# A change to a kernel

A Trainium2 kernel in raw Bass. Each change is traced through the code before it is run; then its result is given, and at the end why.

## The inputs

From the reference program:

~~~python
D_MODEL = 1024
BATCH = 1
SEQ = 256
DEPTH = 1
DEC_BATCH = 8
DEC_SEQ = 16
PAST_LEN = 256
CHUNK = 64
Q_BLOCK = 128
N_MEM = 256
H_MLA = 8
Q_LORA = 256
KV_LORA = 128
NOPE_DIM = 64
ROPE_DIM = 32
V_DIM = 64
ROPE_THETA = 10000.0
MLA_SCALE = (NOPE_DIM + ROPE_DIM) ** -0.5
H_FOX = 8
HD_FOX = 64
FOX_SCALE = HD_FOX ** -0.5
FORGET_BIAS_INIT = 3.0
H_MEM = 4
HD_MEM = 128
MEM_SCALE = HD_MEM ** -0.5
N_BRANCH = 3
N_EXPERTS = 64
TOP_K = 8
N_GROUPS = 8
TOPK_GROUPS = 4
D_EXPERT = 256
D_SHARED = 256
ROUTED_SCALE = 2.5
ALPHA = (2 * DEPTH) ** 0.25
BETA = (8 * DEPTH) ** -0.25
NORM_EPS = 1e-5
NEG_INF = -1e30
IN_WIDTHS = (Q_LORA, KV_LORA, ROPE_DIM, H_FOX * HD_FOX, H_FOX * HD_FOX, H_FOX * HD_FOX, H_FOX,
             H_MEM * HD_MEM, N_BRANCH * D_MODEL)
D_IN = sum(IN_WIDTHS)
kernel_name = "hybrid_mla_fox_memory_moe_stream_step"
~~~

The reference program's inputs, by name, type and shape:

~~~text
x_prompt: float32 [1, 256, 1024]
x_sample: float32 [8, 16, 1024]
mem_prompt: float32 [1, 256, 1024]
cache_mla_latent: float32 [1, 8, 256, 128]
cache_mla_krope: float32 [1, 8, 256, 32]
cache_fox_k: float32 [1, 8, 256, 8, 64]
cache_fox_v: float32 [1, 8, 256, 8, 64]
cache_fox_logf: float32 [1, 8, 256, 8]
cache_mem_k: float32 [1, 8, 256, 4, 128]
cache_mem_v: float32 [1, 8, 256, 4, 128]
ln1_g: float32 [1, 1024]
ln1_b: float32 [1, 1024]
w_in: float32 [1, 1024, 5544]
b_f: float32 [1, 8]
q_norm_g: float32 [1, 256]
w_q_up: float32 [1, 256, 768]
kv_norm_g: float32 [1, 128]
w_kv_up: float32 [1, 128, 1024]
w_mem_k: float32 [1, 1024, 512]
w_mem_v: float32 [1, 1024, 512]
w_br_mla: float32 [1, 512, 1024]
w_br_fox: float32 [1, 512, 1024]
w_br_mem: float32 [1, 512, 1024]
w_out: float32 [1, 1024, 1024]
ln2_g: float32 [1, 1024]
ln2_b: float32 [1, 1024]
w_router: float32 [1, 1024, 64]
router_bias: float32 [1, 64]
w_e_gate: float32 [1, 64, 1024, 256]
w_e_up: float32 [1, 64, 1024, 256]
w_e_down: float32 [1, 64, 256, 1024]
w_s_gate: float32 [1, 1024, 256]
w_s_up: float32 [1, 1024, 256]
w_s_down: float32 [1, 256, 1024]
~~~

## The kernel

This version passes the check below. Parts that the changes do not touch are left out, as marked.

~~~python
from contextlib import ExitStack
import numpy as np
import concourse.bass as bass
from concourse import mybir
F32 = mybir.dt.float32
I32 = mybir.dt.int32
ALU = mybir.AluOpType
ACT = mybir.ActivationFunctionType
AX = mybir.AxisListType.X
P = 128
D = 1024
KD = D // P
SEQ, NB, NQ, PAST, NMEM = 256, 8, 16, 256, 256
TT = 3
T = TT * P
H, HM = 8, 4
QL, KVL, RD, ND = 256, 128, 32, 64
CHUNK = 64
E, TOPK, NG, TG = 64, 8, 8, 4
FE = 256
CAP = 64
PAIRS = E // 2
CHUNK_CAP = 32
MORE = 92
# ... lines 25 to 31 stand in the diff
MLA_SCALE = float(96 ** -0.5)
FOX_SCALE = 0.125
MEM_SCALE = float(128 ** -0.5)
# ... lines 35 to 38 left out
    _o += _w
CST = {}
# ... lines 41 to 47 stand in the diff
NMASK = T + H * 256 + NB * P
MR = RD + 8
# ... lines 50 to 56 stand in the diff
    keys[0, 64:128] = keys[1, 192:256] = NEG
    keys[:, 256:] = np.where(np.arange(P)[None, :] // NQ == np.arange(8)[:, None], 0.0, NEG)
    prompt = np.zeros((8, H, 256), np.float32)
# ... lines 60 to 66 stand in the diff
    s = np.arange(P)[:, None]
    t = np.arange(P)[None, :]
    put("ident", np.eye(P))
    put("tri", s <= t)
# ... lines 71 to 80 left out
    pos = np.concatenate([np.arange(SEQ), PAST + np.arange(P) % NQ]).astype(np.float32)
# ... lines 82 to 86 left out
    oh = np.zeros((40, 8))
    oh[0:8] = np.eye(8)
    oh[32:40] = np.eye(8)
    put("oh", oh)
    put("eps", np.full((P, 1), EPS))
# ... lines 92 to 97 stand in the diff
    for h in range(H):
        for q in range(2):
            u.append(("mla", "p", h, q, P, (q + 1) * P))
    for h in range(H):
# ... lines 102 to 109 left out
def w_units():
    w = []
    def both(name, col, n):
# ... lines 113 to 129 left out
def plan():
    U = units()
# ... lines 132 to 221 left out
def build(nc, a, outs):
    U = units()
# ... lines 224 to 250 left out
    with ExitStack() as ctx:
        def region(name, cols):
            return ctx.enter_context(nc.sbuf_tensor(name, [P, cols], F32))
        def sem(name):
            return ctx.enter_context(nc.semaphore(name))
# ... lines 256 to 258 left out
            def take(self, *shape):
                n = int(np.prod(shape))
                v = self.reg[:, self.at:self.at + n]
                self.at += n
                assert self.at <= self.cols, (self.at, self.cols)
                if len(shape) == 2:
                    v = v.rearrange("p (a b) -> p a b", b=shape[1])
                if len(shape) == 3:
                    v = v.rearrange("p (a b c) -> p a b c", b=shape[1], c=shape[2])
                return v
# ... lines 269 to 274 left out
        R_Y = region("merge", y_cols)
        R_W = region("weight_ring", w_cols)
# ... lines 277 to 282 stand in the diff
            return cst[0:rows, o:o + w]
        ident = cc("ident")
        rope_t = cc("rope").rearrange("p (j c) -> p j c", j=TT)
        wring = R_W[:, :].rearrange("p (s k n) -> p s k n", s=NW, k=4)
# ... lines 287 to 362 left out
        N = Space(R_Y, y_cols)
        w_rt = R_O[:, 3072:3584].rearrange("p (k e) -> p k e", k=KD)
        rb_b = R_O[:, 4352:4416]
        sc, sel, masked, rep, mask, tmp3 = (N.take(TT, E) for _ in range(6))
        g8 = N.take(24, 8)
        gs, gm = N.take(24), N.take(24)
        TGP = R_W[:, 6144:6144 + TT * COLS * 3].rearrange("p (j x) -> p j x", j=TT)
# ... lines 370 to 380 stand in the diff
        empty = N.take(1)
        XO = Space(R_O, o_cols)
        onehot = [XO.take(TT, 2, CAP) for _ in range(2)]
        after_onehot = XO.at
# ... lines 385 to 398 left out
        ew_down = [v[:, 4096:6144].rearrange("p (m n) -> p m n", m=2) for v in ew]
# ... lines 400 to 405 stand in the diff
        free = {r: sem(f"{r}_free") for r in "PSTV"}
# ... lines 407 to 418 left out
        dve_step = sem("dve_step")
# ... lines 420 to 446 left out
        flag_ready = sem("flag_ready")
# ... lines 448 to 453 left out
        idx_ready = sem("idx_ready")
# ... lines 455 to 457 left out
        column_copied = sem("column_copied")
# ... lines 459 to 474 left out
        tokens_loaded = sem("tokens_loaded")
# ... lines 476 to 487 stand in the diff
            "br_mla": a["w_br_mla"][0], "br_fox": a["w_br_fox"][0], "br_mem": a["w_br_mem"][0], "out": a["w_out"][0],
# ... lines 489 to 493 left out
        def if_more(eng):
            eng.wait_ge(flag_ready, 1)
            n = eng.value_load(table[0:1, MORE:MORE + 1], min_val=0, max_val=MORE)
            return eng.If(n > 4)
        def strips(q, quad):
            return [(h * CHUNK_CAP, CHUNK_CAP, h) for h in range(4)] if quad else [(h * CAP, CAP, 2 * q + h) for h in range(2)]
        tiles = [ps["V"][0], ps["V"][1], ps["S"][1]]
# ... lines 501 to 517 left out
        def _(sp):
            def load_pair(n, q, experts):
# ... lines 520 to 522 left out
                for h, e in enumerate(experts):
                    sp.dma_start(ew_gate[2 * q + h], w_eg[bass.ds(e, 1)].rearrange("e (p k) f -> p (e k) f", p=P)).then_inc(gate_loaded[q], 16)
                if later:
                    sp.wait_ge(up_done, n - 1)
                for h, e in enumerate(experts):
                    sp.dma_start(ew_up[2 * q + h], w_eu[bass.ds(e, 1)].rearrange("e (p k) f -> p (e k) f", p=P)).then_inc(up_loaded2[q], 16)
                if later:
                    sp.wait_ge(down_done, 2 * n - 2)
                for h, e in enumerate(experts):
                    sp.dma_start(ew_down[2 * q + h], w_ed[bass.ds(e, 1)].rearrange("e (p m) n -> p (e m) n", p=P)).then_inc(down_loaded[q], 16)
            def load_chunks(j):
# ... lines 534 to 538 left out
                sp.wait_ge(gate_done, PAIRS + j)
                for h in range(4):
                    sp.dma_start(ew_gate[h], w_eg[bass.ds(e[h], 1)].rearrange("e (p k) f -> p (e k) f", p=P)).then_inc(gate_loaded[h // 2], 16)
                sp.wait_ge(up_done, PAIRS + j)
                for h in range(4):
                    sp.dma_start(ew_up[h], w_eu[bass.ds(e[h], 1)].rearrange("e (p k) f -> p (e k) f", p=P)).then_inc(up_loaded2[h // 2], 16)
                sp.wait_ge(down_done, 2 * (PAIRS + j))
                for h in range(4):
                    sp.dma_start(ew_down[h], w_ed[bass.ds(e[h], 1)].rearrange("e (p m) n -> p (e m) n", p=P)).then_inc(down_loaded[h // 2], 16)
# ... lines 548 to 550 left out
            sp.dma_start(ident, a["consts"][:, 0:P]).then_inc(ident_loaded, 16)
# ... lines 552 to 555 left out
            sp.dma_start(cst[:, P:NCST], a["consts"][:, P:NCST]).then_inc(cst_loaded, 16)
# ... lines 557 to 559 left out
            for dst, at, n in ((krT[RD:MR, :], m0, T), (qrP.rearrange("p h c -> p (h c)")[RD:MR, :], m0 + T, H * 256),
                               (qrS.rearrange("p b c -> p (b c)")[RD:MR, :], m0 + T + H * 256, NB * P)):
                sp.dma_start(dst, a["consts"][0:8, at:at + n]).then_inc(masks_loaded, 16)
            for t, v, n in ((gq_b, "q_norm_g", 256), (gkv_b, "kv_norm_g", 128), (b_f_b, "b_f", 8)):
                sp.dma_start(t, a[v].to_broadcast([P, n])).then_inc(vec_loaded, 16)
            sp.dma_start(w_kv, a["w_kv_up"][0]).then_inc(up_loaded, 16)
# ... lines 566 to 571 stand in the diff
                w_load(sp, n)
            def wait_unit(kind, b, ring):
                n = next(i for i, u in enumerate(U) if u[:3] == (kind, "s", b))
# ... lines 575 to 597 left out
            for n in range(first_of["br"], len(WU)):
                w_load(sp, n)
                if n == 36:
                    sp.wait_ge(done["V"], done_at("V", "b", *MERGE[-1]))
                    sp.dma_start(w_rt, rowblocks(a["w_router"][0], 0, KD, 0, E)).then_inc(router_loaded, 16)
                    sp.dma_start(rb_b, a["router_bias"].to_broadcast([P, E])).then_inc(router_loaded, 16)
                if n in (32, 35):
                    load_pair((32, 35).index(n), (32, 35).index(n), [2 * (32, 35).index(n), 2 * (32, 35).index(n) + 1])
                if n == 29:
                    sp.wait_ge(done["V"], done_at("V", "b", 0, 0, 0))
                    sp.dma_start(lngb[:, 0:D], a["ln1_g"].to_broadcast([P, D])).then_inc(ln_loaded, 16)
# ... lines 609 to 614 left out
            sp.dma_start(tokens, a["consts"][:, NCST:NCST + T]).then_inc(tokens_loaded, 16)
# ... lines 616 to 618 left out
            sp.wait_ge(flag_ready, 1)
# ... lines 620 to 638 left out
        def _(pool):
# ... lines 640 to 650 left out
            pool.wait_ge(free["P"], done_at("P", "mv", 1))
# ... lines 652 to 660 stand in the diff
            pool.wait_ge(xg_cleared, 1)
            def gather(n, q):
                pool.wait_ge(idx_ready, n + 1)
                if not isinstance(n, int) or n >= 2:
                    pool.wait_ge(xg_turned, 2 * n - 2)
                pool.sem_inc(gathers_started, 1)
                pool.indirect_dma_start(xg[q], None, x1_dram, bass.IndirectOffsetOnAxis(ap=idx[:, q:q + 1], axis=0),
                                        bounds_check=T - 1, oob_is_err=False).then_inc(xg_loaded[q], 16)
# ... lines 669 to 671 left out
            nc.gpsimd.memset(xg[1], 0.0).then_inc(xg_cleared, 1)
# ... lines 673 to 679 stand in the diff
                gather(n, n % 2)
            pool.wait_ge(xg_loaded[0], 16 * (FIXED // 2 + 1))
            pool.wait_ge(xg_loaded[1], 16 * (FIXED // 2))
            with if_more(pool):
# ... lines 684 to 688 left out
                pool.wait_ge(xg_loaded[0], 16 * (LAST // 2 + 2))
                pool.wait_ge(xg_loaded[1], 16 * (LAST // 2 + 2))
        @block.tensor
        def _(pe):
# ... lines 693 to 705 left out
            def tok_major(st, first, src, j, w):
                out = bank(st)
                for k in range(KD):
                    if k % 4 == 0:
                        slot = w_wait(first + k // 4)
# ... lines 711 to 719 left out
            def scores(n):
                kind, g, i, q, rows, keys = U[n]
# ... lines 722 to 755 left out
            def values(n):
                kind, g, i, q, rows, keys = U[n]
# ... lines 758 to 791 left out
            def gate_products(n, k0):
# ... lines 793 to 796 left out
                for k in (k0, k0 + 1):
# ... lines 798 to 805 stand in the diff
                              start=(j == 0), stop=(j == TT - 1))
                last.then_inc(slots_done, 1)
            def more_chunks(k):
                if k == 0:
                    pe.wait_ge(mask_ready, 1)
                    for j in range(TT):
                        last = mm(ps["S"][1][0:E, 0:1], mask[:, j, :], cc("ones")[:, 0:1], start=(j == 0), stop=(j == TT - 1))
# ... lines 813 to 822 stand in the diff
                st = ("P", "sh", m)
                out = bank(st) if first else ps["P"][pos_in[st] % 2]
                if first:
# ... lines 826 to 836 left out
            for st in PLAN:
                ring, key = st[0], st[1:]
                if ring == "T":
                    if key[0] == "x":
                        _, j, half = key
# ... lines 842 to 846 left out
                    elif key[0] == "mem":
                        _, j, half = key
# ... lines 849 to 867 left out
                    elif key[0] == "qr":
                        _, j, half = key
# ... lines 870 to 972 left out
                elif ring == "V":
# ... lines 974 to 1010 left out
                    elif key[0] == "out":
                        _, j, half = key
# ... lines 1013 to 1042 left out
                    elif key[0] == "shd":
                        _, j, half = key
# ... lines 1045 to 1051 left out
            def turn(n, q, count):
# ... lines 1053 to 1055 left out
                xv = xg[q].rearrange("c (d k) -> c k d", k=KD)
                for half in range(2):
# ... lines 1058 to 1064 stand in the diff
                        pe.wait_ge(sems[c], at)
                    for k in range(KD):
                        for r, wide, h in strips(q, quad):
                            last = mm(bank[r:r + wide, 0:256], xgT[q][:, k, r:r + wide], w[h][:, k, :], start=(k == 0), stop=(k == KD - 1))
                    last.then_inc(finished, 1)
# ... lines 1070 to 1076 stand in the diff
                pe.wait_ge(yo_ready, 2 * n + 2)
                pe.wait_ge(back_ready, n + 1)
                for k in range(6):
                    if k >= 2:
                        pe.wait_ge(added, 6 * n + 4 + k)
                    mm(tiles[k % 3][:, :], back[1 - q][:, (k // 2) * P:(k // 2 + 1) * P], yo[1 - q][:, (k % 2) * 512:(k % 2 + 1) * 512],
# ... lines 1083 to 1089 stand in the diff
                    pe.wait_ge(added, 6 * n + 10 + half)
                    for m in range(2):
                        for r, wide, h in strips(q, quad):
                            last = mm(ps["V"][half][r:r + wide, :], hidT[:, m, r:r + wide],
                                      ew_down[h][:, m, half * 512:(half + 1) * 512], start=(m == 0), stop=(m == 1))
                    last.then_inc(down_done, 1)
            pe.wait_ge(free["T"], count["T"])
            turn(0, 0, 1)
            pe.wait_ge(idx_ready, 2)
# ... lines 1099 to 1119 stand in the diff
                    pe.wait_ge(last_added, k - 2)
                mm(tiles[k % 3][:, :], back[0][:, (k // 2) * P:(k // 2 + 1) * P], yo[0][:, (k % 2) * 512:(k % 2 + 1) * 512],
                   start=True, stop=True).then_inc(last_summed, 1)
        @block.scalar
        def _(act):
            chain = [0]
            def link(ins):
                chain[0] += 1
                ins.then_inc(act_step, 1)
                act.wait_ge(act_step, chain[0])
# ... lines 1130 to 1143 left out
            eps = cc("eps")
            for st in PLAN:
# ... lines 1146 to 1222 left out
                elif ring == "ln1stats":
                    j = key[0]
                    act.wait_ge(lnv_ready, j + 1)
                    fn(rst[:, j:j + 1], rt[:, 0, 2 * j + 1:2 * j + 2], ACT.Sqrt, bias=eps).then_inc(rstd1_ready, 1)
# ... lines 1227 to 1229 left out
            def pair(n, q):
                act.wait_ge(gate_done, n + 1)
                fn(sil, ps["P"][0][:, 0:256], ACT.Silu).then_inc(silu_ready, 1)
                act.wait_ge(back_ready, n + 2)
                for half in range(2):
                    act.wait_ge(down_done, 2 * n + half + 1)
                    fn(yo[q][:, half * 512:(half + 1) * 512], ps["V"][half][:, :], ACT.Copy, scale=now_info[:, q, 1:2])\
                        .then_inc(yo_ready, 1)
# ... lines 1238 to 1242 left out
            act.wait_ge(yo_ready, 2 * FIXED + 2)
            with if_more(act):
# ... lines 1245 to 1247 left out
                act.wait_ge(yo_ready, 2 * LAST + 2)
            act.sem_inc(pairs_over, 1)
            for j in range(TT):
                act.wait_ge(lnv_ready, TT + j + 1)
                fn(rst[:, j:j + 1], rt[:, 0, 2 * j + 1:2 * j + 2], ACT.Sqrt, bias=eps).then_inc(rstd1_ready, 1)
# ... lines 1253 to 1264 stand in the diff
                link(V.tensor_tensor(t[1], a2, sin, ALU.mult))
                link(V.tensor_tensor(out[..., 0:16], t[0], t[1], ALU.subtract))
                link(V.tensor_tensor(t[0], a1, sin, ALU.mult))
                link(V.tensor_tensor(t[1], a2, cos, ALU.mult))
                link(V.tensor_tensor(out[..., 16:32], t[0], t[1], ALU.add))
            def prep(n):
                kind, g, i, q, rows, keys = U[n]
# ... lines 1272 to 1274 left out
                if n >= 3:
                    dve.wait_ge(done["S"], n - 2)
# ... lines 1277 to 1279 left out
                    link(V.tensor_scalar(LH[i % 2], FX, cc("oh")[:, i:i + 1], None, ALU.mult))
                if g == "s" and kind == "fox":
                    ts = slice(256 + NQ * i, 256 + NQ * (i + 1))
                    fx = FX[:, NQ * i:NQ * (i + 1)].unsqueeze(1).to_broadcast([P, H, NQ])
                    oh = cc("stack")[:, H * i:H * (i + 1)].unsqueeze(2).to_broadcast([P, H, NQ])
# ... lines 1285 to 1297 left out
            def norm_apply(j, base, ready):
                xv = x_sb[:, j, :]
                dve.wait_ge(lnv_ready, base + j + 1)
                link(V.scalar_tensor_tensor(xv, xv, rt[:, 0, 2 * j:2 * j + 1], lngb[:, 0:D], ALU.subtract, ALU.mult))
                dve.wait_ge(rstd1_ready, base + j + 1)
# ... lines 1303 to 1309 stand in the diff
                link(V.tensor_tensor(sel, sc, rb_b.unsqueeze(1).to_broadcast([P, TT, E]), ALU.add))
                for j in range(TT):
                    for g in range(NG):
                        ins = V.max(g8[:, j * NG + g, :], sel[:, j, g * 8:(g + 1) * 8])
# ... lines 1314 to 1319 left out
                for j in range(TT):
                    V.tensor_tensor(more[j], gk[j], gi[j], ALU.is_gt)
                    ins = V.tensor_tensor(same[j], gk[j], gi[j], ALU.is_equal)
                link(ins)
                link(V.tensor_tensor(rep, rep, cc("before").unsqueeze(1).to_broadcast([P, TT, E]), ALU.mult))
                link(V.tensor_tensor(masked, masked, rep, ALU.add))
                for j in range(TT):
                    ins = V.tensor_reduce(gm[:, j * 8:(j + 1) * 8], more[j], AX, ALU.add)
# ... lines 1328 to 1331 left out
                for j in range(TT):
                    ins = V.tensor_tensor(grouped[j], sel[:, j, :].rearrange("p (g c) -> p g c", g=8), keep[j], ALU.mult)
                link(ins)
                link(V.tensor_scalar(gm, gm, 1.0, 1e30, ALU.subtract, ALU.mult))
                for j in range(TT):
                    ins = V.tensor_tensor(grouped[j], grouped[j], keep[j], ALU.add)
                link(ins)
                for j in range(TT):
                    ins = V.max(t8[:, j, :], masked[:, j, :])
                link(ins)
                for j in range(TT):
                    ins = V.match_replace(rep[:, j, :], t8[:, j, :], masked[:, j, :], -3e38)
                link(ins)
                V.tensor_tensor(mask, rep, masked, ALU.not_equal).then_inc(mask_ready, 1)
                dve.wait_ge(mask_ready, 1)
                link(V.tensor_tensor(rep, sc, mask, ALU.mult))
# ... lines 1348 to 1402 stand in the diff
                dve.wait_ge(info_ready, n + 1)
                V.tensor_copy(idx[:, par:par + 1], fresh[:, 0:1]).then_inc(idx_ready, 1)
                ins = V.tensor_copy(info[:, bass.ds(n, 1), :].rearrange("p o c -> p (o c)"), fresh)
                if kept:
                    link(ins)
            for st in PLAN:
                ring, key = st[0], st[1:]
                if ring == "T":
# ... lines 1411 to 1413 left out
                    if key[0] in ("x", "mem", "x1"):
                        dst = {"x": xT, "mem": memT, "x1": xT}[key[0]]
                        _, j, half = key
# ... lines 1417 to 1424 left out
                    elif key[0] == "qr":
                        _, j, half = key
# ... lines 1427 to 1442 left out
                    elif key[0] in ("cfk", "cmk"):
                        _, b, t = key
# ... lines 1445 to 1449 left out
                    elif key[0] == "o":
                        kind, g, i, q, rows, keys = U[key[1]]
# ... lines 1452 to 1525 left out
                    V.tensor_reduce(mx[0:rows, n:n + 1], ps["S"][n % 2][0:rows, 0:nk * P], AX, ALU.max, negate=True)\
# ... lines 1527 to 1531 left out
                    dve.sem_inc(free["S"], 1)
# ... lines 1533 to 1538 left out
                elif ring == "V":
# ... lines 1540 to 1594 left out
                    elif key[0] == "out":
                        _, j, half = key
# ... lines 1597 to 1606 left out
                    elif key[0] == "flag":
                        link(V.tensor_reduce(wsum[0:1, 0:1], src[0:1, 0:P], AX, ALU.max))
                        V.tensor_copy(flag_i[0:1, 0:1], wsum[0:1, 0:1]).then_inc(flag_ready, 1)
                        last = V.tensor_copy(wsum[0:1, 1:2], wsum[0:1, 0:1])
                    elif key[0] == "shd":
                        _, j, half = key
# ... lines 1613 to 1638 left out
                elif ring == "shact":
                    dve.wait_ge(free["P"], done_at("P", "sh", 3))
                    V.tensor_tensor(sh_sil, sh_sil, sh_up, ALU.mult).then_inc(hidden_ready, 1)
            def take_turned(n, par):
# ... lines 1643 to 1649 stand in the diff
                if turned:
                    take_turned(n + 1, 1 - q)
                dve.wait_ge(hid_turned, n + 1)
                V.tensor_copy(hidT.rearrange("p m c -> p (m c)"), ps["S"][0][:, 0:256]).then_inc(hidT_ready, 1)
                for k in range(6):
                    dve.wait_ge(summed, 6 * n + k + 1)
                    add_tile(k).then_inc(added, 1)
# ... lines 1657 to 1668 stand in the diff
            dve.sem_inc(added, 6)
            dve.wait_ge(tokens_loaded, 16)
# ... lines 1671 to 1699 stand in the diff
                    dve.wait_ge(last_summed, k + 1)
# ... lines 1701 to 1717 left out
def kernel(**inputs):
# ... lines 1719 to 1722 left out
    for name in _INS:
        v = np.ascontiguousarray(inputs[name])
# ... lines 1725 to 1731 stand in the diff
    return tuple(r.results[0][n] for n, _ in _OUTS)
~~~

## The check

Each version is built for the chip and then run in the instruction-level simulator with its race detector on. The run must end, and the outputs must be finite and agree with the reference within bounds. A version can fail by a data race, a semaphore race, a deadlock, NaN or inf, wrong values, a read of memory that it has not written, or a refusal by the build. The simulator fills memory that was never written with NaN and refuses most reads of bytes that still belong to an earlier tile.

## Change 1, to the kernel above

~~~diff
--- before.py
+++ after.py
@@ -25,7 +25,9 @@
 FIXED = PAIRS + 1
 LAST = PAIRS + MORE // 4
 EARLY = PAIRS // 2 - 2
-COLS = E + MORE + 16
+LISTED = 5
+COLS = 2 * LISTED
+STEPS = LAST + 4
 ALPHA = 2.0 ** 0.25
 EPS = 1e-5
 NEG = -1e30
@@ -41,7 +43,7 @@
 _c = 0
 for _n, _w in (("ident", 128), ("tri", 128), ("ones", 256), ("blk", 128), ("strict", 128), ("causal", 128),
                ("wfox", 240), ("stack", 64), ("rope", 96), ("iota", MORE), ("tok", 3),
-               ("oh", 8), ("eps", 1), ("unused", 1), ("chunks", 10), ("before", 64)):
+               ("oh", 8), ("eps", 1), ("unused", 1), ("chunks", 10), ("before", 64), ("keys", 64)):
     CST[_n] = (_c, _w)
     _c += _w
 NCST = _c
@@ -50,7 +52,8 @@
 GATES = 24
 MERGE = [(cb, br, m) for cb in range(2) for br in range(3) for m in range(4)]
 def constants():
-    c = np.zeros((P, NCST + T + NMASK), np.float32)
+    c = np.zeros((P, NCST + T + NMASK + 2 * STEPS), np.float32)
+    c[:, NCST + T + NMASK:] = np.tile(np.array([4096.0, 0.0]), (P, STEPS))
     c[:, NCST:NCST + T] = np.arange(T)
     masks = c[0:8, NCST + T:]
     keys = np.zeros((8, T), np.float32)
@@ -60,7 +63,7 @@
     prompt[0, :, 0:64] = prompt[1, :, 128:192] = 1.0
     masks[:, 0:T] = keys
     masks[:, T:T + H * 256] = prompt.reshape(8, H * 256)
-    masks[:, T + H * 256:] = np.repeat(np.eye(8), P, axis=1)
+    masks[:, T + H * 256:NMASK] = np.repeat(np.eye(8), P, axis=1)
     def put(name, a):
         o, w = CST[name]
         c[:a.shape[0], o:o + w] = a
@@ -92,6 +95,8 @@
     put("unused", 4096 + s)
     put("chunks", np.broadcast_to(CAP + CHUNK_CAP * np.arange(10), (P, 10)))
     put("before", np.broadcast_to((np.arange(8)[None, :] < np.arange(8)[:, None]).reshape(1, 64), (P, 64)))
+    e = np.arange(E)
+    put("keys", np.broadcast_to(STEPS * CAP * (e % 2) + e // 2 + 1 - STEPS, (P, E)))
     return c
 def units():
     u = []
@@ -277,6 +282,7 @@
         R_A = region("arena", a_cols)
         R_M = region("small", m_cols)
         idx = ctx.enter_context(nc.sbuf_tensor("idx", [P, 8], I32))
+        row_idx = ctx.enter_context(nc.sbuf_tensor("row_idx", [P, TT * TOPK], I32))
         table = ctx.enter_context(nc.sbuf_tensor("table", [1, 96], I32))
         def cc(name, rows=P):
             o, w = CST[name]
@@ -370,11 +376,16 @@
         tgp = TGP.rearrange("p j (e c) -> p j e c", c=3)
         t8 = N.take(TT, TOPK)
         wsum = N.take(TT)
-        counts, chunks, first, more_n = (N.take(1) for _ in range(4))
+        counts, chunks, first = (N.take(1) for _ in range(3))
         over = N.take(10)
-        offs = N.take(MORE)
-        since, is_in, begun, shift = (N.take(MORE) for _ in range(4))
-        pcol = [N.take(TT, 12) for _ in range(2)]
+        since, is_in, begun = (N.take(MORE) for _ in range(3))
+        pcol = [N.take(TT, 6) for _ in range(2)]
+        weight, dest, far, place = (N.take(TT, E) for _ in range(4))
+        chunks_of = N.take(E)
+        far_base = N.take(E)
+        key8, weight8 = N.take(TT, TOPK), N.take(TT, TOPK)
+        chosen = R_W[:, 6400:6912].rearrange("p (k e) -> p k e", k=TOPK)
+        entries = N.take(TT * TOPK, 2)
         info = N.take(LAST + 4, 2)
         now_info = N.take(2, 2)
         fresh = N.take(2)
@@ -400,6 +411,7 @@
         sh_gate, sh_upw = (R_W[:, i * 2048:(i + 1) * 2048].rearrange("p (k f) -> p k f", k=KD) for i in range(2))
         sh_down = R_W[:, 4096:6144].rearrange("p (m n) -> p m n", m=2)
         gates_dram = nc.dram_tensor("gates", (GATES, P, T), F32, kind="Internal").ap()
+        rows_dram = nc.dram_tensor("slot_rows", (P * STEPS, 2), F32, kind="Internal").ap()
         x1_dram = nc.dram_tensor("x1_rows", (T, D), F32, kind="Internal").ap()
         ps = {r: [ctx.enter_context(nc.psum_tensor(f"ps_{r}{i}", [P, 512], F32)) for i in range(2)] for r in "PSTV"}
         done = {r: sem(f"{r}_done") for r in "PSTV"}
@@ -476,12 +488,14 @@
         counts_copied = sem("counts_copied")
         chunks_ready = sem("chunks_ready")
         chunks_done = sem("chunks_done")
-        tgp_cleared = sem("tgp_cleared")
+        rows_cleared = sem("rows_cleared")
+        rows_ready = sem("rows_ready")
+        rows_stored = sem("rows_stored")
+        rows_loaded = sem("rows_loaded")
         begun_ready = sem("begun_ready")
         pairs_over = sem("pairs_over")
         last_summed = sem("last_summed")
         last_added = sem("last_added")
-        more_step = sem("more_step")
         out_ready = sem("out_ready")
         d_of = {
             "lat": a["w_in"][0], "in": a["w_in"][0], "mem_k": a["w_mem_k"][0], "mem_v": a["w_mem_v"][0],
@@ -566,6 +580,7 @@
             sp.dma_start(w_q, rowblocks(a["w_q_up"][0], 0, 2, 0, 768)).then_inc(up_loaded, 16)
             for j in range(2):
                 sp.dma_start(mem_sb[:, j, :], a["mem_prompt"][0, j * P:(j + 1) * P]).then_inc(mem_loaded[j], 16)
+            sp.dma_start(rows_dram.rearrange("(p s) c -> p (s c)", p=P), a["consts"][:, NCST + T + NMASK:]).then_inc(rows_cleared, 16)
             for n in range(4, 14):
                 w_load(sp, n)
             for n in range(14, 14 + NW):
@@ -652,9 +667,6 @@
             pool.dma_start(flat_out("p_mem_v", 2), mv_tok).then_inc(stored, 16)
             pool.wait_ge(stored, 16 * PROJ_STORES)
             pool.wait_ge(done["V"], done_at("V", "out", TT - 1, 1))
-            nc.gpsimd.memset(TGP, 0.0).then_inc(tgp_cleared, 1)
-            pool.wait_ge(tgp_cleared, 1)
-            nc.gpsimd.memset(tgp[:, :, :, 2], -1.0).then_inc(tgp_cleared, 1)
             nc.gpsimd.memset(xg[0], 0.0).then_inc(xg_cleared, 1)
             nc.gpsimd.memset(back[1], 0.0).then_inc(back_ready, 1)
             pool.wait_ge(x1_stored, 16)
@@ -673,7 +685,19 @@
             pool.wait_ge(xg_cleared, 2)
             gather(1, 1)
             gather(2, 0)
-            with pool.Fori(0, EARLY) as i:
+            gather(3, 1)
+            gather(4, 0)
+            pool.wait_ge(rows_cleared, 16)
+            pool.wait_ge(rows_ready, 2)
+            for n in range(TT * TOPK):
+                if n >= 4:
+                    pool.wait_ge(rows_stored, 16 * (n - 3))
+                pool.indirect_dma_start(rows_dram, bass.IndirectOffsetOnAxis(ap=row_idx[:, n:n + 1], axis=0), entries[:, n, :], None,
+                                        bounds_check=P * STEPS - 1, oob_is_err=False).then_inc(rows_stored, 16)
+            pool.wait_ge(rows_stored, 16 * TT * TOPK)
+            pool.dma_start(info[:, LISTED:STEPS, :].rearrange("p s c -> p (s c)"),
+                           rows_dram.rearrange("(p s) c -> p (s c)", p=P)[:, 2 * LISTED:2 * STEPS]).then_inc(rows_loaded, 16)
+            with pool.Fori(1, EARLY) as i:
                 for q in range(2):
                     gather(i * 2 + q + 3, 1 - q)
             for n in range(2 * EARLY + 3, FIXED):
@@ -798,8 +822,8 @@
                     last = mm(out[:, 0:T], slot[:, k % 4, m * P:(m + 1) * P], xT[:, k, :], start=(k == 0), stop=(k == KD - 1))
                 if k0 == KD - 2:
                     last.then_inc(done["P"], 1)
-            def slot_tokens(n, par, quad=False):
-                w = 12 if quad else 6
+            def slot_tokens(n, par):
+                w = 6
                 pe.wait_ge(onehot_built, n + 1)
                 for j in range(TT):
                     last = mm(ps["S"][0][:, 0:w], onehot[par][:, j].rearrange("p h c -> p (h c)"), pcol[par][:, j, 0:w],
@@ -813,10 +837,10 @@
                     last.then_inc(chunks_done, 1)
                 elif k == 1:
                     pe.wait_ge(chunks_ready, 1)
-                    mm(ps["S"][1][0:E, 0:1], cc("strict")[0:E, 0:E], chunks[0:E, :], start=True, stop=True).then_inc(chunks_done, 1)
+                    mm(ps["S"][1][0:E, 0:1], cc("strict")[0:E, 0:E], chunks[0:E, :], start=True, stop=True)
+                    mm(ps["S"][1][:, P:P + E], cc("ones")[0:E, 0:P], chunks_of[0:E, :], start=True, stop=True).then_inc(chunks_done, 1)
                 else:
                     pe.wait_ge(begun_ready, 1)
-                    mm(ps["S"][1][:, 0:MORE], cc("ones")[0:E, 0:P], shift[0:E, :], start=True, stop=True)
                     mm(ps["S"][1][0:1, P:P + MORE], cc("tok")[0:E, 0:1], is_in[0:E, :], start=True, stop=True)
                     mm(ps["S"][1][0:1, P + MORE:P + MORE + 1], cc("ones")[0:E, 0:1], chunks[0:E, :], start=True, stop=True).then_inc(chunks_done, 1)
             def shared_products(m, first):
@@ -1058,7 +1082,7 @@
                     for k in range(4):
                         last = nc.tensor.transpose(ps["T"][half][:, k * P:(k + 1) * P], xv[:, half * 4 + k, :], ident)
                     last.then_inc(xg_turned, 1)
-            def step(n, q, loaded, quad=False, turned=None, listed=False, lists=None):
+            def step(n, q, loaded, quad=False, turned=None, listed=False, lists=LISTED):
                 pe.wait_ge(xgT_ready, 2 * n + 2)
                 for sems, w, bank, finished in ((gate_loaded, ew_gate, ps["P"][0], gate_done), (up_loaded2, ew_up, ps["P"][1], up_done)):
                     for c, at in loaded:
@@ -1070,7 +1094,7 @@
                 if turned is not None:
                     turn(n + 1, 1 - q, turned)
                 pe.wait_ge(hid_ready, n + 1)
-                pe.wait_ge(idx_ready, n + 3 if lists is None else lists)
+                pe.wait_ge(idx_ready, lists)
                 for m in range(2):
                     last = nc.tensor.transpose(ps["S"][0][:, m * P:(m + 1) * P], hid.rearrange("c (f m) -> c m f", m=2)[:, m, :], ident)
                 last.then_inc(hid_turned, 1)
@@ -1083,7 +1107,7 @@
                        start=True, stop=True).then_inc(summed, 1)
                 pe.wait_ge(hidT_ready, n + 1)
                 if listed:
-                    slot_tokens(n + 3, 1 - q, quad or (isinstance(n, int) and n + 3 >= PAIRS))
+                    slot_tokens(n + 3, 1 - q)
                 for c, at in loaded:
                     pe.wait_ge(down_loaded[c], at)
                 for half in range(2):
@@ -1099,21 +1123,20 @@
             slot_tokens(2, 0)
             pe.wait_ge(free["P"], count["P"])
             pe.wait_ge(free["V"], count["V"])
-            with pe.Fori(0, EARLY) as i:
+            for n in range(2):
+                step(n, n, [(n, 32)], turned=n + 1, listed=True, lists=n + 3)
+            with pe.Fori(1, EARLY) as i:
                 for q in range(2):
-                    step(i * 2 + q, q, [(q, 32 * (i + 1))], turned=i + 1 + q, listed=True)
+                    step(i * 2 + q, q, [(q, 32 * (i + 1))], turned=i + 1 + q)
             for n in range(2 * EARLY, PAIRS):
-                step(n, n % 2, [(n % 2, 32 * (n // 2 + 1))], turned=(n + 1) // 2 + 1, listed=n + 3 < FIXED, lists=min(n + 3, FIXED))
-            step(PAIRS, 0, [(0, 32 * (PAIRS // 2 + 1)), (1, 32 * (PAIRS // 2 + 1))], quad=True, lists=FIXED)
+                step(n, n % 2, [(n % 2, 32 * (n // 2 + 1))], turned=(n + 1) // 2 + 1)
+            step(PAIRS, 0, [(0, 32 * (PAIRS // 2 + 1)), (1, 32 * (PAIRS // 2 + 1))], quad=True)
             with if_more(pe):
-                for n in range(FIXED, FIXED + 2):
-                    slot_tokens(n, n % 2, True)
                 turn(FIXED, FIXED % 2, FIXED // 2 + 1)
-                slot_tokens(FIXED + 2, FIXED % 2, True)
                 with pe.Fori(0, (LAST - FIXED) // 2) as i:
                     for p in range(2):
                         at = 32 * (PAIRS // 2 + 2) + (i * 2 + p) * 32
-                        step(i * 2 + p + FIXED, 1 - p, [(0, at), (1, at)], quad=True, turned=i + (FIXED + 1) // 2 + 1, listed=True)
+                        step(i * 2 + p + FIXED, 1 - p, [(0, at), (1, at)], quad=True, turned=i + (FIXED + 1) // 2 + 1)
             pe.wait_ge(pairs_over, 2)
             for k in range(6):
                 if k >= 3:
@@ -1253,12 +1276,11 @@
         @block.vector
         def _(dve):
             V = nc.vector
-            steps = {dve_step: 0, more_step: 0}
-            now = [dve_step]
+            steps = [0]
             def link(ins):
-                steps[now[0]] += 1
-                ins.then_inc(now[0], 1)
-                dve.wait_ge(now[0], steps[now[0]])
+                steps[0] += 1
+                ins.then_inc(dve_step, 1)
+                dve.wait_ge(dve_step, steps[0])
             def rope(out, src, cos, sin, t):
                 a1, a2 = src[..., 0:16], src[..., 16:32]
                 link(V.tensor_tensor(t[0], a1, cos, ALU.mult))
@@ -1303,7 +1325,6 @@
                 link(V.reciprocal(rst[:, j:j + 1], rst[:, j:j + 1]))
                 V.scalar_tensor_tensor(xv, xv, rst[:, j:j + 1], lngb[:, D:2 * D], ALU.mult, ALU.add).then_inc(ready, 1)
             def route():
-                dve.wait_ge(tgp_cleared, 2)
                 dve.wait_ge(ez_ready, 1)
                 link(V.tensor_scalar(sel, sel, 1.0, None, ALU.add))
                 link(V.reciprocal(sc, sel))
@@ -1348,55 +1369,66 @@
                 link(V.tensor_reduce(wsum, rep, AX, ALU.add))
                 link(V.reciprocal(wsum, wsum))
                 for j in range(TT):
-                    V.tensor_scalar(tgp[:, j, 0:E, 1], rep[:, j, :], wsum[:, j:j + 1], 2.5, ALU.mult, ALU.mult)
-                    ins = V.tensor_scalar(tgp[:, j, 0:E, 0], mask[:, j, :], 0.0, cc("tok")[:, j:j + 1], ALU.mult, ALU.add)
+                    V.tensor_scalar(tgp[:, j, :, 0], mask[:, j, 0:COLS], 0.0, cc("tok")[:, j:j + 1], ALU.mult, ALU.add)
+                    ins = V.tensor_scalar(weight[:, j, :], rep[:, j, :], wsum[:, j:j + 1], 2.5, ALU.mult, ALU.mult)
                 link(ins)
-                link(V.tensor_scalar(tgp[:, :, 0:E, 0], tgp[:, :, 0:E, 0], 1.0, None, ALU.add))
+                V.tensor_scalar(tgp[:, :, :, 0], tgp[:, :, :, 0], 1.0, None, ALU.add)
+                link(V.tensor_copy(tgp[:, :, :, 1], weight[:, :, 0:COLS]))
             def tables():
                 dve.wait_ge(free["V"], done_at("V", "pos"))
-                link(V.tensor_scalar(tgp[:, :, 0:E, 2], rep, -1.0, None, ALU.add))
+                link(V.tensor_scalar(tgp[:, :, :, 2], rep[:, :, 0:COLS], -1.0, None, ALU.add))
+            def list_rows():
+                link(V.tensor_tensor(dest, mask, cc("keys").unsqueeze(1).to_broadcast([P, TT, E]), ALU.mult))
+                link(V.scalar_tensor_tensor(dest, rep, float(STEPS), dest, ALU.mult, ALU.add))
+                link(V.tensor_tensor(far, rep, far_base.unsqueeze(1).to_broadcast([P, TT, E]), ALU.add))
+                link(V.tensor_scalar(place, far, 1.0 / 128, -63.5 / 128, ALU.mult, ALU.add))
+                link(V.tensor_scalar(place, place, 2.0 ** 23, None, ALU.add))
+                link(V.tensor_scalar(place, place, 2.0 ** 23, float(1 - P * STEPS), ALU.subtract, ALU.mult))
+                link(V.scalar_tensor_tensor(far, far, float(STEPS), place, ALU.mult, ALU.add))
+                link(V.scalar_tensor_tensor(far, far, float(PAIRS + 1), dest, ALU.add, ALU.subtract))
+                link(V.scalar_tensor_tensor(far, rep, float(CAP + 1), far, ALU.is_ge, ALU.mult))
+                link(V.tensor_tensor(dest, dest, far, ALU.add))
+                for j in range(TT):
+                    ins = V.max(key8[:, j, :], dest[:, j, :])
+                link(ins)
+                V.tensor_scalar(row_idx[:, :], key8.rearrange("p j k -> p (j k)"), -1.0, None, ALU.add).then_inc(rows_ready, 1)
+                for j in range(TT):
+                    link(V.tensor_tensor(chosen, dest[:, j, :].unsqueeze(1).to_broadcast([P, TOPK, E]),
+                                         key8[:, j, :].unsqueeze(2).to_broadcast([P, TOPK, E]), ALU.is_equal))
+                    link(V.tensor_tensor(chosen, chosen, weight[:, j, :].unsqueeze(1).to_broadcast([P, TOPK, E]), ALU.mult))
+                    link(V.tensor_reduce(weight8[:, j, :], chosen, AX, ALU.add))
+                token = cc("tok").unsqueeze(2).to_broadcast([P, TT, TOPK])
+                both = entries.rearrange("p (j k) c -> p j k c", j=TT)
+                link(V.tensor_copy(both[:, :, :, 0], token))
+                V.tensor_copy(both[:, :, :, 1], weight8).then_inc(rows_ready, 1)
             def more_chunks(k):
                 dve.wait_ge(chunks_done, k + 1)
                 if k == 0:
                     link(V.tensor_copy(counts[0:E], ps["S"][1][0:E, 0:1]))
                     link(V.tensor_scalar(over[0:E], cc("chunks", E), counts[0:E], None, ALU.is_lt))
-                    V.tensor_reduce(chunks[0:E], over[0:E], AX, ALU.add).then_inc(chunks_ready, 1)
+                    link(V.tensor_reduce(chunks[0:E], over[0:E], AX, ALU.add))
+                    V.tensor_scalar(chunks_of[0:E], cc("strict", E)[:, 0:E], chunks[0:E], None, ALU.mult).then_inc(chunks_ready, 1)
                 elif k == 1:
                     link(V.tensor_copy(first[0:E], ps["S"][1][0:E, 0:1]))
                     link(V.tensor_scalar(since[0:E], cc("iota", E), first[0:E], None, ALU.subtract))
                     link(V.tensor_scalar(begun[0:E], since[0:E], 0.0, None, ALU.is_ge))
-                    link(V.scalar_tensor_tensor(is_in[0:E], since[0:E], chunks[0:E], begun[0:E], ALU.is_lt, ALU.mult))
-                    link(V.tensor_scalar(shift[0:E], since[0:E], float(CHUNK_CAP), float(CAP) - 4096.0, ALU.mult, ALU.add))
-                    V.tensor_tensor(shift[0:E], shift[0:E], is_in[0:E], ALU.mult).then_inc(begun_ready, 1)
+                    link(V.tensor_scalar(far_base, ps["S"][1][:, P:P + E], float(CHUNK_CAP), float(-CAP - 1), ALU.mult, ALU.add))
+                    V.scalar_tensor_tensor(is_in[0:E], since[0:E], chunks[0:E], begun[0:E], ALU.is_lt, ALU.mult).then_inc(begun_ready, 1)
                 else:
                     V.tensor_copy(table[0:1, 0:MORE + 1], ps["S"][1][0:1, P:P + MORE + 1]).then_inc(flag_ready, 1)
-                    link(V.tensor_scalar(offs, ps["S"][1][:, 0:MORE], 4096.0, None, ALU.add))
-            def more_columns(lo, hi):
-                dve.wait_ge(flag_ready, 1)
-                for i in range(lo, hi):
-                    e = dve.value_load(table[0:1, i:i + 1], min_val=0, max_val=E - 1)
-                    ins = V.tensor_copy(tgp[:, :, E + i:E + i + 1, :].rearrange("p j o c -> p j (o c)"),
-                                        tgp[:, :, bass.ds(e, 1), :].rearrange("p j o c -> p j (o c)"))
-                link(ins)
-                at = tgp[:, :, E + lo:E + hi, 2]
-                link(V.tensor_tensor(at, at, offs[:, lo:hi].unsqueeze(1).to_broadcast([P, TT, hi - lo]), ALU.subtract))
-            def build_onehot(n, par, quad=False):
-                strips_n, wide = (4, CHUNK_CAP) if quad else (2, CAP)
-                first_col = E + (n - PAIRS) * 4 if quad else 2 * n
-                V.tensor_copy(pcol[par][:, :, 0:3 * strips_n], tgp[:, :, bass.ds(first_col, strips_n), :].rearrange("p j h c -> p j (h c)"))\
-                    .then_inc(column_copied, 1)
+            def build_onehot(n, par):
+                V.tensor_copy(pcol[par], tgp[:, :, 2 * n:2 * n + 2, :].rearrange("p j h c -> p j (h c)")).then_inc(column_copied, 1)
                 dve.wait_ge(column_copied, n + 1)
-                iota = cc("iota")[:, 0:wide].unsqueeze(1).to_broadcast([P, strips_n, wide])
+                iota = cc("iota")[:, 0:CAP].unsqueeze(1).to_broadcast([P, 2, CAP])
                 for j in range(TT):
-                    pos = pcol[par][:, j, 0:3 * strips_n].rearrange("p (h c) -> p h c", c=3)[:, :, 2:3].to_broadcast([P, strips_n, wide])
-                    oh = onehot[par][:, j].rearrange("p h c -> p (h c)").rearrange("p (h c) -> p h c", c=wide)
-                    ins = V.tensor_tensor(oh, iota, pos, ALU.is_equal)
+                    pos = pcol[par][:, j, :].rearrange("p (h c) -> p h c", c=3)[:, :, 2:3].to_broadcast([P, 2, CAP])
+                    ins = V.tensor_tensor(onehot[par][:, j], iota, pos, ALU.is_equal)
                 ins.then_inc(onehot_built, 1)
-            def copy_slots(n, par, quad=False, kept=False):
+            def copy_slots(n, par, kept=False):
                 dve.wait_ge(slots_done, n + 1)
                 out = ps["S"][0]
                 V.tensor_scalar(empty, out[:, 0:1], 0.0, cc("unused"), ALU.is_equal, ALU.mult).then_inc(empty_found, 1)
-                for h, (r, wide, _) in enumerate(strips(0, quad)):
+                for h, (r, wide, _) in enumerate(strips(0, False)):
                     V.tensor_copy(fresh[r:r + wide, 1:2], out[r:r + wide, 3 * h + 1:3 * h + 2])
                 dve.wait_ge(empty_found, n + 1)
                 V.scalar_tensor_tensor(fresh[:, 0:1], out[:, 0:1], -1.0, empty, ALU.add, ALU.add).then_inc(info_ready, 1)
@@ -1643,7 +1675,10 @@
                 for half in range(2):
                     dve.wait_ge(xg_turned, 2 * n + half + 1)
                     V.tensor_copy(xgT[par][:, half * 4:half * 4 + 4, :], ps["T"][half][:, :].rearrange("p (k c) -> p k c", k=4)).then_inc(xgT_ready, 1)
-            def pair(n, q, quad=False, turned=True, listed=True, built=True):
+            def copy_row(n, par):
+                dve.wait_ge(rows_loaded, 16)
+                V.tensor_copy(idx[:, par:par + 1], info[:, bass.ds(n, 1), 0:1].rearrange("p o c -> p (o c)")).then_inc(idx_ready, 1)
+            def pair(n, q, turned=True, listed=True):
                 dve.wait_ge(silu_ready, n + 1)
                 dve.wait_ge(up_done, n + 1)
                 V.tensor_tensor(hid, sil, ps["P"][1][:, 0:256], ALU.mult).then_inc(hid_ready, 1)
@@ -1657,12 +1692,12 @@
                 V.tensor_copy(now_info[:, q, :], info[:, bass.ds(n, 1), :].rearrange("p o c -> p (o c)")).then_inc(now_copied, 1)
                 dve.wait_ge(now_copied, n + 1)
                 V.tensor_scalar(back[q], tokens, now_info[:, q, 0:1], None, ALU.is_equal).then_inc(back_ready, 1)
-                if listed:
-                    copy_slots(n + 3, 1 - q, quad or (isinstance(n, int) and n + 3 >= PAIRS))
-                if built:
-                    if isinstance(n, int) and n + 4 == PAIRS:
-                        more_columns(0, 4)
-                    build_onehot(n + 4, q, quad or (isinstance(n, int) and n + 4 >= PAIRS))
+                if isinstance(n, int) and n + 3 < LISTED:
+                    copy_slots(n + 3, 1 - q)
+                elif listed:
+                    copy_row(n + 3, 1 - q)
+                if isinstance(n, int) and n + 4 < LISTED:
+                    build_onehot(n + 4, q)
             def add_tile(k):
                 xv = x_sb[:, k // 2, (k % 2) * 512:(k % 2 + 1) * 512]
                 return V.tensor_tensor(xv, xv, tiles[k % 3][:, :], ALU.add)
@@ -1671,29 +1706,26 @@
             take_turned(0, 0)
             copy_slots(2, 0)
             build_onehot(3, 1)
-            with dve.Fori(0, EARLY) as i:
+            pair(0, 0)
+            list_rows()
+            pair(1, 1)
+            with dve.Fori(1, EARLY) as i:
                 for q in range(2):
                     pair(i * 2 + q, q)
             for n in range(2 * EARLY, FIXED):
-                pair(n, n % 2, quad=n >= PAIRS, turned=n + 1 < FIXED, listed=n + 3 < FIXED, built=n + 4 < FIXED)
+                pair(n, n % 2, turned=n + 1 < FIXED, listed=n + 3 < FIXED)
             dve.wait_ge(added, 6 * FIXED + 6)
             dve.wait_ge(back_ready, FIXED + 1)
             with if_more(dve):
-                now[0] = more_step
-                more_columns(4, MORE)
-                for n in range(FIXED, FIXED + 2):
-                    build_onehot(n, n % 2, True)
-                    copy_slots(n, n % 2, True)
-                build_onehot(FIXED + 2, FIXED % 2, True)
+                copy_row(FIXED, FIXED % 2)
+                copy_row(FIXED + 1, 1 - FIXED % 2)
                 take_turned(FIXED, FIXED % 2)
-                copy_slots(FIXED + 2, FIXED % 2, True)
-                build_onehot(FIXED + 3, 1 - FIXED % 2, True)
+                copy_row(FIXED + 2, FIXED % 2)
                 with dve.Fori(0, (LAST - FIXED) // 2) as i:
                     for p in range(2):
-                        pair(i * 2 + p + FIXED, 1 - p, quad=True)
+                        pair(i * 2 + p + FIXED, 1 - p)
                 dve.wait_ge(added, 6 * LAST + 6)
                 dve.wait_ge(back_ready, LAST + 1)
-                now[0] = dve_step
             dve.sem_inc(pairs_over, 1)
             for j in range(TT):
                 for k in (2 * j, 2 * j + 1):
@@ -1725,7 +1757,7 @@
         arrays[name] = v
         a[name] = nc.dram_tensor(name, v.shape, F32, kind="ExternalInput").ap()
     arrays["consts"] = constants()
-    a["consts"] = nc.dram_tensor("consts", (P, NCST + T + NMASK), F32, kind="ExternalInput").ap()
+    a["consts"] = nc.dram_tensor("consts", (P, NCST + T + NMASK + 2 * STEPS), F32, kind="ExternalInput").ap()
     outs = {n: nc.dram_tensor(n, s, F32, kind="ExternalOutput").ap() for n, s in _OUTS}
     build(nc, a, outs)
     r = run_bass_kernel_spmd(nc, [arrays], core_ids=[0])
~~~

### Trace

1. The hunks, in order.
 - Constants: `LISTED = 5`, `COLS = 10`. `LAST = 32 + 23 = 55`, so `STEPS = 59`. `consts` gains 118 columns of (4096, 0) and a `keys` table.
 - Buffers: int32 `row_idx` and DRAM `rows_dram` (7552, 2). `TGP` shrinks, the merge space gains `weight, dest, far, place` and others, and `chosen` sits at 6400:6912 of the weight ring.
 - Semaphores: `tgp_cleared` and `more_step` go; `rows_cleared`, `rows_ready`, `rows_stored` and `rows_loaded` arrive.
 - SP clears `rows_dram`. Pool drops the `TGP` memsets, issues gathers 3 and 4 early, scatters 24 times, and loads `info[:, 5:59]`.
 - PE: `slot_tokens` only for n < 5; `lists=LISTED`; a new product into `ps["S"][1][:, 128:192]`.
 - DVE: `list_rows`, `copy_row`, `far_base`; `more_columns` and the quad one-hots are removed.

2. Does removing the `TGP` memsets leave unwritten bytes? `TGP` is now 3×10×3 = 90 columns. Fields 0 and 1 are written in `route`, and field 2 by `tensor_scalar(tgp[:, :, :, 2], rep[:, :, 0:COLS], ...)`. `build_onehot` reads experts 2n and 2n+1 for n ≤ 4, so at most expert 9. All ten are written. `chosen` starts at 6400, past 6234, and inside the old `TGP` span that ended at 7692. The lost wait on `tgp_cleared`, which carried Pool's wait on `done["V"]` for "out" to DVE, is replaced by the chain through the layer norm and `ez_ready`, whose producers are partly left out.

3. Does the early-pair chain block? Before `pair(0)`, slots 0 to 2 are listed and one-hot 3 is built. PE step 0 waits `idx_ready` 3, then runs `slot_tokens(3, 1)`. `pair(0)` copies slot 3 and builds one-hot 4 in buffer 0. Step 1 waits 4 and runs `slot_tokens(4, 0)`; `pair(1)` copies slot 4, making `idx_ready` 5. Step 2 onward waits 5, so `ps["S"][0]` is not overwritten before the last `copy_slots` has read it.

4. Can Pool and DVE wait on each other? `gather(4, 0)` needs `idx_ready` 5 and `xg_turned` 6, and turn 2 is in PE step 1. None of this needs `rows_loaded`. `list_rows` lies between `pair(0)` and `pair(1)`, so `rows_ready` reaches 2. `copy_row(5, 1)` in `pair(2)` then waits for Pool's load. The loop resumes with `gather(5)` at i = 1. Its last trip, i = 13, gives 29 and 30, and the Python loop begins at 31. No cycle appears.

5. Is `rows_stored` well ordered? Up to four scatters share it: at n = 4 the wait is 16 while scatters 0 to 3 may all be incrementing. The Trainium skill's DMA page warns that two in-flight DMAs sharing a semaphore make such a partial wait ambiguous. Here the partial wait only throttles issue; `row_idx` and `entries` have separate columns per n, and the load follows the full `16 * TT * TOPK`. The data is sound, though a strict detector could still object.

6. Are the ordinary row numbers right? For a chosen expert, `dest = STEPS*(CAP*(e%2) + rep - 1) + e//2 + 1`. With e = 63 and rep = 2 that is 59×65 + 32 = 3867, so row 3866, which is slot 65, step 31. Unchosen experts give 0, and the smallest chosen key is 1, so `V.max` takes the eight chosen ones. Every value is below 7553 and exact in fp32. The layout "(p s) c" agrees.

7. What do the far rows give? `far = rep + 32*first - 65` numbers overflow entries from 0. The intended row is (far mod 128)×59 + 32 + far//128, and `1 - P*STEPS = -7551` suits that if `place` is floor(far/128). The floor comes from adding 2^23 to (far − 63.5)/128, storing fp32, then subtracting 2^23.

8. Is the floor right at the first entries? At far = 128 the value is 64.5/128 = 0.504, and above 2^23 the spacing is 1, so the result is 1. At far = 0 it is −0.496, so the sum lies below 2^23, where fp32 spacing is 0.5. 8388607.504 rounds to 8388607.5, and subtracting leaves −0.5, not 0. Every far with (far − 63.5)/128 < −0.25, that is far = 0 to 31, gets −0.5. From far = 32 (−0.246) the result is 0.

9. Following −0.5: `place` becomes −0.5 × −7551 = 3775.5. For far = 0 the key is 0 + 3775.5 + 33 = 3808.5 and the row 3807.5, where row 32 was intended. Integer conversion gives 3807 or 3808, which is slot 64 of step 31 or 32. Step 31 slot 64 is expert 63's first entry; step 32 slot 64 is the third chunk strip, which likely loads another expert's weights or none of this list's. Either way the pair is likely computed with the wrong expert, and it may overwrite a valid row. For far = 1 the row is 3866.5, again between steps 31 and 32.

10. Does another line mask it? `scalar_tensor_tensor(far, rep, 65, far, is_ge, mult)` zeroes the term only when rep ≤ 64. Overflow entries keep it. The first overflowing expert has `first = 0`, so its entries 65 to 96 are exactly far 0 to 31. Any expert above 64 tokens triggers this. The mean load is 384×8/64 = 48, and the always-executed chunk step serves such experts, so overflow is plausible, but the routing counts are not printed.

11. Remaining places. The bounds check does not drop row 3807, which is below 7551. `4096` in unused slots exceeds `T - 1`, and `oob_is_err=False` skips it; `xg` was zeroed at the start, so stale rows stay finite, and `back` matches no token. `info` columns 5:59 from DMA and 0:5 from DVE are disjoint. `far_base` is written with a link before `begun_ready`, and its product lies in `ps["S"][1][:, 128:192]` ahead of the later overwrite. The merge space grows by about 3 KiB per partition; `y_cols` is left out, so no sum can be formed.

12. Weighing: the rounding error is arithmetic and independent of schedule, needing only one expert past 64 tokens. It produces finite but misplaced rows. The shared `rows_stored` count and possible row collisions are lesser risks of a race report. The forecast is wrong values, with a pass if no expert overflows.

Verdict before the run: it gives wrong values (chance of passing: 27 in 100).

### Result

The version failed with a semaphore race.

~~~text
SemaphoreRace: Pool (I-1936) waits for semaphore $205 rows_stored >= 16, which can be met by Pool (I-1924) (incremented it to 16) and also by Pool (I-1933) (incremented it to 64): on hardware the wait may pass after either.
~~~

## Trying a fix

Step 5 named it: I-1936 is scatter 4's wait for 16, I-1924 scatter 0, I-1933 scatter 3, all four in flight. Each wait must count every issued scatter, which also orders their writes. Step 8's rounding slip is mended too: 1.5 times 2^23 keeps the spacing at 1.

~~~diff
--- before.py
+++ after.py
@@ -691,6 +691,6 @@
             pool.wait_ge(rows_ready, 2)
             for n in range(TT * TOPK):
-                if n >= 4:
-                    pool.wait_ge(rows_stored, 16 * (n - 3))
+                if n >= 1:
+                    pool.wait_ge(rows_stored, 16 * n)
                 pool.indirect_dma_start(rows_dram, bass.IndirectOffsetOnAxis(ap=row_idx[:, n:n + 1], axis=0), entries[:, n, :], None,
                                         bounds_check=P * STEPS - 1, oob_is_err=False).then_inc(rows_stored, 16)
@@ -1383,6 +1383,6 @@
                 link(V.tensor_tensor(far, rep, far_base.unsqueeze(1).to_broadcast([P, TT, E]), ALU.add))
                 link(V.tensor_scalar(place, far, 1.0 / 128, -63.5 / 128, ALU.mult, ALU.add))
-                link(V.tensor_scalar(place, place, 2.0 ** 23, None, ALU.add))
-                link(V.tensor_scalar(place, place, 2.0 ** 23, float(1 - P * STEPS), ALU.subtract, ALU.mult))
+                link(V.tensor_scalar(place, place, 1.5 * 2.0 ** 23, None, ALU.add))
+                link(V.tensor_scalar(place, place, 1.5 * 2.0 ** 23, float(1 - P * STEPS), ALU.subtract, ALU.mult))
                 link(V.scalar_tensor_tensor(far, far, float(STEPS), place, ALU.mult, ALU.add))
                 link(V.scalar_tensor_tensor(far, far, float(PAIRS + 1), dest, ALU.add, ALU.subtract))
~~~

Every wait on rows_stored now equals the sum of all increments issued before it, and the next scatter is issued after the wait, so no uncounted increment can meet it. Pool waits only on its own scatters, so no cycle arises. Far entries 0 to 31 now round to 0. The remaining risk is a fault in the loaded rows or in left-out lines that the early stop hid. Chance of passing: 76 in 100.

The patched version passed the check.

The run confirms that waiting for `16 * n` ends the race report; the patched version was not run on a chip. It adds more order than the semaphore rule needs: no two scatters overlap now, where the change allowed four. "Each wait must count every issued scatter" is too strong, since one semaphore per scatter in flight would also do. The rounding hunk was not tested alone, so whether it was needed is not proven.

## Why change 1 failed

The rule: an increment that a wait does not count, but that could help to meet it in place of a counted one, is safe only when it is ordered after that wait, or after the increments that the wait does count. Scatters in flight together have neither order. It is the case of the Trainium skill's DMA page, which asks for one semaphore per in-flight slot. Before the change there were no scatters here; the lists came from one-hots, each with its own counted step.

On a chip this wait only paces issue: `row_idx` and `entries` have separate columns, and the load follows the full `16 * TT * TOPK` = 384. The reported wait therefore guards no data in the printed lines, so likely only the checker objects. Whether concurrent 8-byte writes to one table are safe is a separate question, not run.

The trace in hindsight. Step 5 found the exact place and the right numbers, then closed it with "The data is sound, though a strict detector could still object." It left the objection as a mere possibility, though the check lists a semaphore race as a failure in itself, and this one does not depend on the inputs.

Step 12 then ranked it below a fault that needs an expert with more than 64 tokens, reversing certain and possible.

The floor arithmetic of steps 8 and 9 recounts correctly, but no run tested its effect: the failing version stopped at the semaphore race, and the patched version mends both at once. There `1.5 * 2.0 ** 23` keeps the spacing at 1 on both sides of the sum, so far 0 to 31 give 0.

To carry over. When a change issues several DMAs on one semaphore and paces them with a partial count, check whether a DMA that a threshold does not count can be outstanding beside those that it does, and so help to meet it; under this check that fails even if no data depends on the wait. Several DMAs in flight on one semaphore are fine when the wait counts them all.
